# A change to a kernel

A Trainium2 kernel in raw Bass. Each change is traced through the code before it is run; then its result is given, and at the end why.

## The inputs

From the reference program:

~~~python
D_MODEL = 1024
BATCH = 1
SEQ = 512
DEPTH = 2
GRID_W = 64
CTX_LEN = 256
HEAD_DIM = 64
ATTN_DIM = D_MODEL // 2
N_Q_HEADS = ATTN_DIM // HEAD_DIM
N_KV_HEADS = N_Q_HEADS // 4
Q_PER_KV = N_Q_HEADS // N_KV_HEADS
KV_DIM = N_KV_HEADS * HEAD_DIM
GMLP_DIM = D_MODEL - ATTN_DIM
GMLP_GROUP_DIM = 128
N_GMLP_GROUPS = GMLP_DIM // GMLP_GROUP_DIM
CHUNK = 128
MIX_DIM = ATTN_DIM + GMLP_DIM
IN_DIM = ATTN_DIM + 2 * KV_DIM + 2 * GMLP_DIM
FF_DIM = 4 * D_MODEL
Q_BLOCK = 128
ROPE_THETA = 10000.0
EPS = 1e-6
N_MOD = 6
D_MIX = 1024
MLA_HEADS = 6
MLA_Q_RANK = 256
MLA_KV_RANK = 128
MLA_NOPE = 64
MLA_ROPE = 32
MLA_V = 64
POOL_WINDOWS = (2, 4, 8, 16)
POOL_GROUP = 64
POOL_WIDTH = POOL_GROUP * len(POOL_WINDOWS)
FOX_HEADS = 6
FOX_HEAD_DIM = 64
FOX_GATE_BIAS_INIT = 2.0
BLOCK_Q = 128
D_FF = 2816
IN_Q_A = MLA_Q_RANK
IN_KV_A = MLA_KV_RANK
IN_K_ROPE = MLA_ROPE
IN_POOL = POOL_WIDTH
IN_FOX_QKV = 3 * FOX_HEADS * FOX_HEAD_DIM
IN_FOX_F = FOX_HEADS
_drawn_inputs = setup_inputs
def setup_inputs(seed=0):
    out = dict(first_inputs(seed))
    for name, value in second_inputs(seed + 1).items():
        if name != "x":
            out[name + "_2"] = value
    return out
def setup_inputs(seed=0):
    import zlib
    import numpy as np
    out = dict(_drawn_inputs(seed))
    spreads = {}
    factors = {'ctx': 3.222,
     'norm1_g': 4.04,
     'q_norm_g': 8.0,
     'k_norm_g': 8.0,
     'gmlp_norm_g': 6.942,
     'b_spatial': 7.113,
     'norm2_g': 2.79,
     'ffn1_norm_2': 8.0,
     'mix_norm_2': 7.382,
     'q_a_norm_2': 8.0,
     'kv_a_norm_2': 21.626,
     'pool_scale_2': 8.0,
     'ffn2_norm_2': 8.0,
     'final_norm_2': 7.877}
    for name, (base, spread) in spreads.items():
        noise = np.random.default_rng([zlib.crc32(name.encode()), seed]).standard_normal(out[name].shape)
        drawn = base * np.exp(spread * noise) if base else spread * noise
        out[name] = __import__('jax').numpy.asarray(drawn.astype(out[name].dtype))
    for name, factor in factors.items():
        out[name] = (out[name] * factor).astype(out[name].dtype)
    return out
~~~

## The kernel

This version passes the check below. Parts that the changes do not touch are left out, as marked.

~~~python
import math
import numpy as np
import concourse.bass as bass
from concourse import mybir
F32 = mybir.dt.float32
F32R = mybir.dt.float32r
ALU = mybir.AluOpType
ACT = mybir.ActivationFunctionType
AX = mybir.AxisListType
P = 128
D = 1024
KD = D // P
T = 512
C = 256
TT = T // P
CT = C // P
EPS = 1e-6
L = 2
HD = 64
# ... lines 20 to 30 left out
BANK = 512
NEG = -1e38
K_IDENT, K_AVG_D, K_AVG256, K_AVG128, K_AVG64, K_ROT64, K_ROTM, K_MASK = [i * P for i in range(8)]
# ... lines 34 to 71 left out
        for half in range(2):
# ... lines 73 to 79 left out
def build_program(nc, a, out):
    from contextlib import ExitStack
    ctx = ExitStack()
    with ctx:
        slab = ctx.enter_context(nc.sbuf_tensor("slab", [P, 53120], F32))
        at = [nc.sbuf_base - 53120 * 4]
# ... lines 86 to 125 left out
        konst = place("konst", [P, 8 * P])
        rope = place("rope", [P, 2, T])
# ... lines 128 to 151 left out
        ps = ctx.enter_context(nc.psum_tensor("ps", [P, 8 * BANK], F32))
        ident = konst[:, K_IDENT:K_IDENT + P]
        def bank(b, n=BANK):
            return ps[:, b * BANK:b * BANK + n]
        def zt(i, s="lat"):
            if s == "lat":
                return z[:, i * T:(i + 1) * T]
            return z[:, 14 * T + i * C:14 * T + (i + 1) * C]
# ... lines 160 to 164 left out
        W = {"lat": T, "ctx": C}
# ... lines 166 to 177 left out
        S = {n: ctx.enter_context(nc.semaphore(n)) for n in names + dma_names}
# ... lines 179 to 197 left out
            def at(self, name, k):
                return self.base[name] + k
# ... lines 200 to 211 left out
        for l in range(L):
            both = ("lat", "ctx")
            more = both if l < L - 1 else ("lat",)
# ... lines 215 to 248 left out
        lat = ("lat",)
        for l in range(L):
            def half(s, m):
# ... lines 252 to 315 left out
        for st in stages:
# ... lines 317 to 361 left out
        rope_tmp = zt(5)
        def squares(t, s):
            if t in (2, 3):
                return zt(8 + t, s)
            if s == "lat":
                return scr[:, 9472:9984] if t == 1 else scr[:, 8960:9472]
            return scr[:, 256:512] if t == 1 else scr[:, 0:256]
# ... lines 369 to 372 left out
        def q_sums(b, sets, i0, i1):
            nt = TT + CT * ("ctx" in sets)
            return bank(b)[:, 0:8 * nt].rearrange("p (t h) -> p t h", h=8)[:, :, 2 * i0:2 * i1]
        def q_scales(sets, i0, i1):
            nt = TT + CT * ("ctx" in sets)
            return rq[:, 0:nt, 2 * i0:2 * i1]
        def q_scale(st, u):
            hd, qt = unit(st, u)
# ... lines 381 to 443 left out
        def unit(st, u):
            pair, r = divmod(u, 2 * st.nq)
            return 2 * pair + r % 2, r // 2
# ... lines 447 to 450 left out
        def all_groups(st):
            found = []
            for u in range(st.heads * st.nq):
                for kts in key_groups(st, unit(st, u)[1]):
# ... lines 455 to 458 left out
        def copies(st, i, act):
            return sum(on_act(st, j) == act for j in range(i))
        def lag(st):
            return 3 if st.first else 4
        def s_slot(st, u, n):
            b = 2 * (u % 2) if st.first else u % 4
            return ps[:, b * BANK:b * BANK + n]
        def s_depth(st):
            return 2 if st.first else 4
        def prepares(st, u):
            pair, r = divmod(u, 2 * st.nq)
# ... lines 470 to 478 left out
        def q_rows(s, hd):
            r = 64 * (hd % 2)
            q = q_hl[hd % 4]
            return zt(hd // 2, s)[r:r + 64, :], q[r:r + 64, 0:W[s]], q[64 - r:128 - r, 0:W[s]]
# ... lines 483 to 500 left out
        def k_part(s):
            return k_all[:, C:C + T] if s == "lat" else k_all[:, 0:C]
# ... lines 503 to 515 left out
        with nc.Block() as block:
            @block.sync
            def _(sp):
                def load_chunk(st, c, slot, kt, src):
# ... lines 520 to 523 left out
                    dst = w_raw[:, slot, 0:kt * P].rearrange("p (k m) -> p k m", m=P)[:, :, off:off + width]
                    sp.dma_start(dst, src).then_inc(w_loaded[slot], 16)
# ... lines 526 to 551 left out
                for st in stages:
                    if st.kind == "setup":
                        sp.dma_start(konst[:], a["consts"][:, 0:8 * P]).then_inc(S["konst_loaded"], 16)
# ... lines 555 to 587 left out
                    elif st.kind == "linear_z2":
# ... lines 589 to 592 left out
                        for c in range(16):
# ... lines 594 to 617 left out
                            else:
                                t = Z2_TILES[c]
                                c0 = 128 * t if t < 3 else 416 + 128 * (t - 3)
# ... lines 621 to 641 left out
                    elif st.kind == "finish":
# ... lines 643 to 647 left out
                        sp.wait_ge(S["stored"], 16 * TT)
            @block.tensor
            def _(pe):
# ... lines 651 to 678 left out
                def run_linear(st, free, banks, xs, splits=None, inputs=None, sums=False):
# ... lines 680 to 687 left out
                    def first_pair(sets):
                        total = kt_of(st) * (len(sets) if inputs == "h_lo" else 1)
                        together = inputs == "h_lo" and not sums
                        if together:
# ... lines 692 to 694 left out
                            pair_done = product_pair([bank(banks["lat"] + s, W["lat"]) for s in range(2)], kt_of(st), *xs["lat"],
                                                     W["lat"], lambda k: pe.wait_ge(S["h_lo"], st.at("h_lo", k + 1 - total)))
# ... lines 697 to 741 left out
                def sums_of(st, banks, name):
                    if feeds(st):
                        pe.wait_ge(S[name], st.at(name, 7))
                        for n, b in zip(feed_ends[id(st)], banks):
                            if turned_sums(n):
# ... lines 747 to 752 stand in the diff
                        for t in rows:
                            mm = nc.tensor.transpose(bank(y_bank(t, m // 4))[:, (m % 4) * P:(m % 4 + 1) * P],
                                                     y_tile(m)[:, t * P:(t + 1) * P], ident)
                    return mm
                h = {s: (HH[s], HL[s]) for s in W}
# ... lines 758 to 761 left out
                for st in stages:
                    if st.kind == "setup":
# ... lines 764 to 767 left out
                        def turn_x(i0, i1):
                            for i in range(i0, i1):
# ... lines 770 to 776 left out
                        pe.wait_ge(S["x_loaded"], 16 * TT)
# ... lines 778 to 831 left out
                    elif st.kind == "linear_z":
                        def free(c, s):
                            pe.wait_ge(S["z_taken"], c + (st.at("z_taken", 0) + s - 1))
                        def chunk(c, name):
# ... lines 836 to 839 left out
                            return products(bank(up_banks[name] + c % 2, W[name]), c % 2, KD, hi, lo, W[name],
                                            before if c == 0 else None)
                        def g_turn(j):
                            for i, s, t in g_tiles(j, st.more):
                                mm = nc.tensor.transpose(g_bank(i, s)[:, t * P:(t + 1) * P], zt(10 + i, s)[:, t * P:(t + 1) * P], ident)
                            mm.then_inc(S["g_turned"], 1)
                        def g_mix(j):
                            pe.wait_ge(S["g_hat"], st.at("g_hat", j + 1))
                            for i, s, t in g_tiles(j, st.more):
# ... lines 849 to 865 stand in the diff
                        product_pair([bank(c, T) for c in range(2)], KD, hh_lat, hl_lat, T,
                                     lambda k: pe.wait_ge(S["h_lo"], st.at("h_lo", k + 1 - 2 * KD)))
                        for c, name in [(0, "ctx"), (1, "ctx")] + [(c, s) for c in range(2, 14) for s in st.more]:
# ... lines 869 to 872 left out
                            if name != (st.sets if c < 2 else st.more)[-1]:
                                continue
                            mm.then_inc(S["chunk_done"], 1)
                            if c == 2:
                                pe.wait_ge(S["z_taken"], st.at("z_taken", 2))
                                for s, b in (("lat", 2), ("ctx", 3)):
                                    mm = nc.tensor.matmul(bank(b, W[s]), konst[:, K_AVG64:K_AVG64 + P], squares(4, s),
                                                          start=True, stop=True)
                                mm.then_inc(S["k_ms"], 1)
                                for s, b in (("lat", 6), ("ctx", 7)):
                                    for t in range(W[s] // P):
# ... lines 884 to 902 left out
                            if c == 7 and feeds(st):
                                pe.wait_ge(S["q_fin"], st.at("q_fin", 1))
# ... lines 905 to 913 left out
                            if c in (11, 12, 13):
# ... lines 915 to 918 left out
                                pe.wait_ge(S["z_taken"], st.at("z_taken", c))
                                pe.wait_ge(S["q_fin"], st.at("q_fin", c - 10))
# ... lines 921 to 933 stand in the diff
                            pe.wait_ge(S["h_lo"], st.at("h_lo", k + 1 - KD))
                        def mla_query(hd):
# ... lines 936 to 945 left out
                        def fox_values(j):
                            pe.wait_ge(S["z_taken"], st.at("z_taken", 7 + j))
# ... lines 948 to 958 left out
                        for c in range(st.chunks):
                            pe.wait_ge(S["w_lo"], st.chunk0 + c + 1)
                            pe.wait_ge(S["z_taken"], st.at("z_taken", c - 1))
# ... lines 962 to 1021 left out
                    elif st.kind == "linear_r":
                        def taken(c, s):
                            pe.wait_ge(S["r_taken"], c + (st.at("r_taken", 0) + s - 1))
                        if st.group is None:
# ... lines 1026 to 1030 left out
                            for c in range(2):
                                pe.wait_ge(S["w_lo"], st.chunk0 + c + 1)
                                taken(0, c)
                                for k in order:
                                    if c == 0 and k in ao:
                                        pe.wait_ge(S["ao_lo"], st.at("ao_lo", ao.index(k) + 1 - len(ao)))
                                    dst = bank(down_banks["lat"] + c)
# ... lines 1038 to 1046 left out
                        elif tail(st):
                            run_linear(st, taken, down_banks, mid2, inputs="mid_lo", splits=[(0, 2, st.sets)])
                            for c in (2, 4, 6):
                                run_linear(st, taken, down_banks, mid2, splits=[(c, c + 2, st.sets)])
                                if c == 4:
                                    turn_y(st, range(4), range(TT))
# ... lines 1053 to 1058 left out
                            turn_y(st, (7,), (0, 1, 2)).then_inc(S["y_turned"], 1)
                        else:
                            run_linear(st, taken, down_banks, mid1 if st.src == "w_ff2" else mid2, inputs="mid_lo")
# ... lines 1062 to 1068 stand in the diff
                            pe.wait_ge(S["r_const"], 4)
                            pe.wait_ge(S["z_taken"], st.at("z_taken", -1))
                            pe.wait_ge(S["mla_qf"], st.at("mla_qf", 0))
# ... lines 1072 to 1078 left out
                        def scores(u):
                            hd, qt = unit(st, u)
                            n = n_keys(st, qt)
                            if st.at("p_exp", u + 1 - s_depth(st)) > 0:
# ... lines 1083 to 1089 stand in the diff
                                if qt == 0:
                                    pe.wait_ge(S["q_los"], st.at("q_los", hd - 1))
                                    pe.wait_ge(S["k_los"], st.qk.at("k_los", 2 + 2 * (hd // 4)))
                                q = q_hl[hd % 4][:, qt * P:(qt + 1) * P]
                                for c0 in range(0, n, BANK):
                                    c1 = min(n, c0 + BANK)
                                    nc.tensor.matmul(dst[:, c0:c1], q, k_hi[:, hd // 4, c0:c1], start=True, stop=False)
                                    mm = nc.tensor.matmul(dst[:, c0:c1], q, k_lo[hd // 4][:, c0:c1], start=False, stop=True)
                            else:
                                if qt == 0:
# ... lines 1100 to 1114 left out
                        def turn_p(v):
                            pe.wait_ge(S["p_norm"], st.at("p_norm", v + 1))
                            p = att_p(st, v, n_keys(st, unit(st, v)[1]))
# ... lines 1118 to 1128 left out
                        def values(v):
                            hd, qt = unit(st, v)
                            pair = hd // 2
                            done = sum(w <= v for w, _ in groups)
                            for act in (True, False):
# ... lines 1134 to 1142 stand in the diff
                            for kt in range(nk):
                                for r in range(2):
# ... lines 1145 to 1148 left out
                                    else:
                                        c0 = kt * P + 64 * r
                                        val = zt(11 + (hd - MLA_H) // 2)[:, c0:c0 + 64]
                                    mm = nc.tensor.matmul(pair_bank(st, pair)[64 * r:64 * r + 64, qt * P:(qt + 1) * P], val,
                                                          att_pt(st, v - 1 + r, kt * P, (kt + 1) * P), start=(kt == 0),
                                                          stop=(kt == nk - 1))
                            mm.then_inc(S["pv_done"], 1)
# ... lines 1156 to 1161 stand in the diff
                                values(u - lag(st) - 2)
                    elif st.kind == "finish":
                        pe.wait_ge(S["sumsq"], st.at("sumsq", 0))
                        for t in range(TT):
                            mm = nc.tensor.matmul(bank(y_bank(3, 1))[:, Y_SUMS + t:Y_SUMS + t + 1], sq_sum2[:, t * P:(t + 1) * P],
                                                  konst[:, K_AVG_D:K_AVG_D + 1], start=True, stop=True)
# ... lines 1168 to 1171 left out
            def _(act):
                def split(g, slot, kt, width=None):
# ... lines 1174 to 1178 left out
                    turn = turns(g, slot)
                    act.wait_ge(w_loaded[slot], turn)
# ... lines 1181 to 1184 left out
                def root(dst, src):
                    return nc.scalar.activation(dst, src, ACT.Sqrt, bias=eps_col[:, 0:1])
                def deferred_root(st):
                    use_table(ACT.Sqrt)
                    act.wait_ge(S["sum_ready"], st.at("sum_ready", 1))
                    root(rstd2, bank(4)).then_inc(S["root_ready"], 1)
# ... lines 1191 to 1198 left out
                def prepare(qk, s, hd):
                    if s == "lat":
                        act.wait_ge(S["q_fin"], qk.at("q_fin", 2 + hd // 2))
                    else:
                        act.wait_ge(S["z_taken"], qk.at("z_taken", 11 + hd // 2))
# ... lines 1204 to 1215 left out
                for st in stages:
                    if st.kind == "setup":
# ... lines 1218 to 1241 left out
                        def take_x(i0, i1):
                            for i in range(i0, i1):
                                act.wait_ge(S["x_turned"], i + 1)
                                t, k0 = i // 2, 4 * (i % 2)
                                dst = x_lat[:, k0:k0 + 4, t * P:(t + 1) * P] if t < TT else \
# ... lines 1247 to 1259 left out
                        hi_copy(mask_r[:], konst[:, K_MASK:K_MASK + P]).then_inc(S["r_const"], 1)
# ... lines 1261 to 1266 left out
                        act.wait_ge(S["x_copied"], 2 * TT)
                        square_x("lat", 0)
                        take_x(2 * TT, 2 * (TT + CT))
                        act.wait_ge(S["x_copied"], 2 * (TT + CT))
                        square_x("ctx", KD)
                    elif st.kind == "norm":
                        use_table(ACT.Sqrt)
                        act.wait_ge(S["sum_ready"], st.at("sum_ready", 1))
                        if st.compact:
                            n = sum(W[s] // P for s in st.sets)
                            root(rs_cols(st.sets), bank(0)[:, 0:n]).then_inc(S["root_ready"], 1)
# ... lines 1278 to 1288 left out
                    elif st.kind == "linear_z2":
                        deferred_root(st)
                        mx = st.mixer
                        for c in range(st.chunks):
# ... lines 1293 to 1296 left out
                            if 1 <= c <= 3:
                                act.wait_ge(S["z_taken"], st.at("z_taken", c))
                                nc.scalar.activation(mla_sq[c - 1], zt(Z2_TILES[c - 1]), ACT.Square).then_inc(S["mla_sq"], 1)
                            if c == 3:
                                act.wait_ge(S["mla_ms"], mx.at("mla_ms", 1))
                                root(mla_rs[1], bank(5)).then_inc(S["mla_root"], 1)
                            if c == 5:
                                act.wait_ge(S["mla_ms"], mx.at("mla_ms", 2))
                                root(mla_rs[0], bank(4)).then_inc(S["mla_root"], 1)
# ... lines 1306 to 1340 left out
                    elif st.kind == "linear_z":
# ... lines 1342 to 1352 left out
                        for c in range(st.chunks):
                            split(st.chunk0 + c + 2, c % 2, KD if c < 12 else next_kt(st))
                            if c == 3:
                                act.wait_ge(S["k_ms"], st.at("k_ms", 1))
                                root(k_rs["lat"], bank(2))
                                root(k_rs["ctx"], bank(3, C)).then_inc(S["k_root"], 1)
# ... lines 1359 to 1373 left out
                            if t <= 4:
# ... lines 1375 to 1378 left out
                                for name in sets:
                                    o = nc.scalar.activation(squares(t, name), bank(up_banks[name] + c % 2, W[name]), ACT.Square)
                            o.then_inc(S["z_taken"], 1)
# ... lines 1382 to 1387 left out
                            if c in (8, 9):
                                kv = c - 8
                                act.wait_ge(S["q_fin"], st.at("q_fin", 1))
# ... lines 1391 to 1397 stand in the diff
                                    prepare(st, "ctx" if "ctx" in st.more else "lat", hd)
                        for i0, i1, b in ((0, 3, 2), (3, 4, 6)):
                            act.wait_ge(S["q_ms"], st.at("q_ms", 1 + i0 // 3))
                            root(q_scales(st.more, i0, i1), q_sums(b, st.more, i0, i1)).then_inc(S["q_root"], 1)
                    elif st.kind == "linear_r":
                        def pair(c, nkt):
                            for s in range(2):
                                split(c + (st.chunk0 + 2 + s), s, nkt)
                                if st.prep:
# ... lines 1407 to 1428 left out
                    elif st.kind == "linear_sqrelu":
                        def pair(c, nkt):
                            for s in range(2):
# ... lines 1432 to 1439 left out
                                for name in st.sets:
                                    dst = m1h_lat if name == "lat" else m1h_ctx
# ... lines 1442 to 1500 left out
                    elif st.kind == "finish":
                        use_table(ACT.Sqrt)
                        act.wait_ge(S["sum_ready"], st.at("sum_ready", 1))
                        root(rs_col[:, 0:TT], bank(y_bank(3, 1))[:, Y_SUMS:Y_SUMS + TT]).then_inc(S["root_ready"], 1)
# ... lines 1505 to 1510 left out
            def _(dve):
                chain = [0]
                def link(ins):
                    chain[0] += 1
                    ins.then_inc(S["dve_chain"], 1)
                    dve.wait_ge(S["dve_chain"], chain[0])
# ... lines 1517 to 1523 left out
                def deferred_rstd(st):
                    dve.wait_ge(S["root_ready"], st.at("root_ready", 1))
                    nc.vector.reciprocal(rstd2, rstd2).then_inc(S["rstd_ready"], 1)
# ... lines 1527 to 1556 left out
                def add_biases():
                    while due:
# ... lines 1559 to 1569 left out
                        nc.vector.tensor_tensor(
                            mod_cols(l, blk)[:, :, 0:conds], sums[:, :, 0:conds],
                            bmod[:, 48 * l + 4 * blk:48 * l + 4 * blk + 4].unsqueeze(2).to_broadcast([P, 4, conds]), ALU.add
                            ).then_inc(S["madd"], 1)
                        if (l, blk) in ((0, 9), (1, 3), (1, 9)):
                            dve.wait_ge(S["madd"], n + 2)
                            link(gain(l, 0 if blk == 3 else 1, conds))
                def low(dst, src, hi):
                    return nc.vector.tensor_tensor(dst, src, hi.bitcast(F32), ALU.subtract)
# ... lines 1579 to 1582 left out
                def prepare2(st, n, hd):
                    for j, (x, hi, lo) in enumerate(split2_of(hd)):
                        dve.wait_ge(S["q_his"], n + j)
                        low(lo, x, hi).then_inc(S["q_los"], 1)
                    if MLA_H <= hd < MLA_H + 4:
                        o = bias_rows(hd)[0]
# ... lines 1589 to 1598 stand in the diff
                    if st.kind == "setup":
                        nc.vector.memset(eps_col[:], EPS)
# ... lines 1601 to 1606 left out
                        for i in range(2):
                            nc.vector.tensor_tensor(sel_b[64 * i:64 * i + 64, 0:FOX_H],
                                                    konst[64 * i:64 * i + 64, K_IDENT + 64 * i:K_IDENT + 64 * i + FOX_H],
                                                    konst[64 * i:64 * i + 64, K_IDENT + 64 * i + 32:K_IDENT + 64 * i + 32 + FOX_H],
                                                    ALU.add).then_inc(S["r_const"], 1)
                        dve.wait_ge(S["rows_copied"], 2)
                        link(nc.vector.tensor_scalar(pc[:, R_QK:R_QK + 2], pc[:, R_QK:R_QK + 2], HD ** -0.5, None, ALU.mult))
# ... lines 1614 to 1617 left out
                        def sum_squares(s, n0):
                            for m in range(KD):
                                dve.wait_ge(S["x_sq"], n0 + m + 1)
                                if m == 0:
                                    nc.vector.tensor_copy(sq_sum[s], x_square(n0)[:, 0:W[s]]).then_inc(S["x_sum"], 1)
# ... lines 1623 to 1633 left out
                    elif st.kind == "norm":
                        add_biases()
                        def rstd(s):
# ... lines 1637 to 1639 left out
                            nc.vector.reciprocal(rs, rs).then_inc(S["rstd_ready"], 1)
# ... lines 1641 to 1653 left out
                        if st.compact:
                            dve.wait_ge(S["root_ready"], st.at("root_ready", 1))
                            nc.vector.reciprocal(rs_cols(st.sets), rs_cols(st.sets)).then_inc(S["rs_col"], 1)
                            dve.wait_ge(S["rs_col"], st.at("rs_col", 1))
                            for i, (s, t) in enumerate([(s, t) for s in st.sets for t in range(W[s] // P)]):
                                nc.vector.tensor_scalar(rs_diag[s][:, t * P:(t + 1) * P], ident, rs_col[:, i:i + 1], float(D),
                                                        ALU.mult, ALU.mult).then_inc(S["rs_diag"], 1)
# ... lines 1661 to 1667 left out
                        for i, (m, s) in enumerate(items):
                            if i == KD and not st.compact:
                                rstd("ctx")
                            if st.to_h:
# ... lines 1672 to 1675 left out
                                nc.vector.scalar_tensor_tensor(norm_tmp[i % 2][:, 0:W[s]], X[s][:, m, :], st.a_col(s, m),
                                                               rs_home(st, s), ALU.mult, ALU.mult).then_inc(S["norm_t"], 1)
# ... lines 1678 to 1681 left out
                    elif st.kind == "linear_z":
# ... lines 1683 to 1695 left out
                        def g_rstd(j):
                            n = len(g_tiles(j, st.more))
                            dve.wait_ge(S["g_root"], st.at("g_root", j + 1))
                            link(nc.vector.reciprocal(grs[:, 0:n, :], grs[:, 0:n, :]))
                            nc.vector.scalar_tensor_tensor(gmu[:, 0:n, :], mv[:, 0:n, 0:1], -1.0, grs[:, 0:n, :], ALU.mult, ALU.mult
                                                           ).then_inc(S["g_rs"], 1)
                        def gated(j):
                            dve.wait_ge(S["g_mixed"], st.at("g_mixed", j + 1))
                            dve.wait_ge(S["z_taken"], st.at("z_taken", 8 + 2 * j))
                            for g in (2 * j, 2 * j + 1):
                                for s in st.more:
                                    nt = W[s] // P
                                    o = nc.vector.scalar_tensor_tensor(
# ... lines 1709 to 1711 left out
                                        ws_bias[:, g:g + 1, :].to_broadcast([P, nt, P]), ALU.mult, ALU.add)
                                link(o)
# ... lines 1714 to 1726 stand in the diff
                                add_biases()
                        half = len(g_tiles(0, st.more)) // 2
                        for c in range(st.chunks):
                            add_pieces(st, c)
                            split(st.chunk0 + c + 2, c % 2, KD if c < 12 else next_kt(st))
                            if c == 4:
                                dve.wait_ge(S["k_root"], st.at("k_root", 1))
                                nc.vector.reciprocal(k_rs["lat"], k_rs["lat"])
                                nc.vector.reciprocal(k_rs["ctx"], k_rs["ctx"]).then_inc(S["k_rs"], 1)
                                dve.wait_ge(S["k_rs"], st.at("k_rs", 1))
                                gk = pc[:, R_QK + 2 + st.l:R_QK + 3 + st.l]
                                nc.vector.scalar_tensor_tensor(zt(4), zt(4), gk, k_rs["lat"], ALU.mult, ALU.mult
                                                               ).then_inc(S["k_n"], 1)
                                nc.vector.scalar_tensor_tensor(k_part("ctx"), zt(4, "ctx"), gk, k_rs["ctx"], ALU.mult, ALU.mult
                                                               ).then_inc(S["k_n"], 1)
                                modulation_done(0, 7)
                            if c == 5:
                                dve.wait_ge(S["rope_loaded"], 16)
                                dve.wait_ge(S["g_turned"], st.at("g_turned", 1))
# ... lines 1746 to 1752 stand in the diff
                            if c == 8:
                                dve.wait_ge(S["ws_loaded"], st.at("ws_loaded", 80))
                                gated(0)
                            if c == 9:
                                modulation_done(2, 7)
                                dve.wait_ge(S["g_turned"], st.at("g_turned", 2))
                                g_stats(1, 0, half)
                                lower_k(st, 0)
                            if c == 10:
# ... lines 1762 to 1781 stand in the diff
                        mx = st.mixer
                        u2 = z[:, 3 * T:5 * T].rearrange("p (j t) -> p j t", j=2)
                        ft = zt(15)[0:FOX_H, :]
                        def normed(k, r, rs):
                            nc.vector.scalar_tensor_tensor(zt(k), zt(k), pc[:, r:r + 1], rs, ALU.mult, ALU.mult
                                                           ).then_inc(S["mla_n"], 1)
                        def rope_query(hd):
# ... lines 1789 to 1794 left out
                            link(nc.vector.scalar_tensor_tensor(mla_tb[64:96, :], b[96:128, :], Q_SCALE2, rope[96:128, 1, :],
                                                                ALU.mult, ALU.mult))
                            x = mla_qt[hd][64:96, :]
                            link(nc.vector.scalar_tensor_tensor(x, b[64:96, :], Q_SCALE2, rope[64:96, 0, :], ALU.mult, ALU.mult))
                            nc.vector.tensor_tensor(x, x, mla_tb[64:96, :], ALU.add).then_inc(S["mla_qf"], 1)
# ... lines 1800 to 1804 left out
                        for c in range(st.chunks):
                            if c < 14:
                                split(st.chunk0 + c + 2, c % 2, KD, z2_width(st, c + 2))
                            if c < len(Z2_TILES):
                                dve.wait_ge(S["chunk_done"], st.chunk0 + c + 1)
                                t = Z2_TILES[c]
                                if 5 <= t < 8:
                                    nc.vector.scalar_tensor_tensor(zt(t), bank(c % 2), HD ** -0.5, rstd2, ALU.mult, ALU.mult
                                                                   ).then_inc(S["z_taken"], 1)
                                else:
                                    nc.vector.tensor_tensor(zt(t), bank(c % 2), rstd2, ALU.mult).then_inc(S["z_taken"], 1)
                            else:
                                nc.vector.memset(marks[:, 0:1], 0.0).then_inc(S["z_taken"], 1)
                            if c == 3:
                                dve.wait_ge(S["z_taken"], st.at("z_taken", 4))
# ... lines 1820 to 1829 left out
                            if c == 5:
# ... lines 1831 to 1834 left out
                                nc.vector.tensor_tensor(x, x, mla_tb[64:96, :], ALU.add).then_inc(S["mla_kr"], 1)
# ... lines 1836 to 1868 left out
                    elif st.kind == "linear_r":
                        add_biases()
                        def pair(c, nkt):
                            for s in range(2):
# ... lines 1873 to 1893 left out
                                if st.prep:
# ... lines 1895 to 1897 left out
                                    nc.vector.tensor_scalar(prep_tmp[s], tile_of(x_lat, c + s), pc[:, bass.ds(c + (r + s), 1)],
                                                            None, ALU.mult).then_inc(S["norm_t"], 1)
# ... lines 1900 to 1931 left out
                    elif st.kind == "linear_glu":
                        if st.group == 0:
                            deferred_rstd(st)
                        def pair(i, nkt):
# ... lines 1936 to 1939 left out
                            nc.vector.tensor_tensor(glu_gate, bank(0), rstd2, ALU.mult).then_inc(S["gate_taken"], 1)
                            split(g0 + 3, 1, nkt)
                            dve.wait_ge(S["chunk_done"], g0 + 2)
                            nc.vector.tensor_tensor(glu_up, bank(1), rstd2, ALU.mult).then_inc(S["up_taken"], 1)
# ... lines 1944 to 1946 left out
                            nc.vector.tensor_tensor(glu_t, glu_up, glu_silu, ALU.mult).then_inc(S["t_ready"], 1)
# ... lines 1948 to 1952 left out
                    elif st.kind == "attention":
# ... lines 1954 to 1960 left out
                        for u in range(U + lag(st) + 3):
                            if u < U:
                                n = n_keys(st, unit(st, u)[1])
                                i = u % (lag(st) + 1)
                                dve.wait_ge(S["s_ready"], st.at("s_ready", u + 1))
# ... lines 1966 to 1972 stand in the diff
                            if 1 <= u <= U:
                                v = u - 1
                                i = v % (lag(st) + 1)
                                dve.wait_ge(S["p_exp"], st.at("p_exp", u))
                                nc.vector.reciprocal(rinv[:, i:i + 1], rsum[:, i:i + 1]).then_inc(S["p_inv"], 1)
# ... lines 1978 to 1991 left out
                            if u < U and prepares(st, u):
# ... lines 1993 to 1995 left out
                                else:
                                    n_prep += 2
# ... lines 1998 to 2005 stand in the diff
                        lower_out(st.heads // 2 - 1)
                    elif st.kind == "finish":
                        dve.wait_ge(S["root_ready"], st.at("root_ready", 1))
                        nc.vector.reciprocal(rs_col[:, 0:TT], rs_col[:, 0:TT]).then_inc(S["rs_col"], 1)
                        dve.wait_ge(S["rs_col"], st.at("rs_col", 1))
                        for t in range(TT):
                            dve.wait_ge(S["y_turned"], st.at("y_turned", int(t == TT - 1)))
                            nc.vector.tensor_scalar(z[:, 4096 + t * D + 512:4096 + (t + 1) * D], bank(y_bank(t, 1)), rs_col[:, t:t + 1],
                                                    None, ALU.mult).then_inc(S["y_scaled"], 1)
            @block.gpsimd
            def _(pool):
                chain = [0]
                def link(ins):
                    chain[0] += 1
                    ins.then_inc(S["pool_chain"], 1)
                    pool.wait_ge(S["pool_chain"], chain[0])
# ... lines 2022 to 2031 left out
                nc.gpsimd.memset(marks[:, 3:4], 0.0).then_inc(S["z_taken"], 2)
# ... lines 2033 to 2036 left out
                for st in stages:
# ... lines 2038 to 2048 left out
                    elif st.kind == "attention":
                        for v in range(st.heads * st.nq):
# ... lines 2051 to 2054 left out
                            nc.gpsimd.tensor_scalar(pr, pr, rinv[:, i:i + 1], 0.0, ALU.mult, ALU.add).then_inc(S["p_norm"], 1)
# ... lines 2056 to 2066 left out
                    elif st.kind == "linear_z2":
# ... lines 2068 to 2073 left out
                        pool.wait_ge(S["z_taken"], st.at("z_taken", 6))
# ... lines 2075 to 2102 left out
~~~

## The check

Each version is built for the chip and then run in the instruction-level simulator with its race detector on. The run must end, and the outputs must be finite and agree with the reference within bounds. A version can fail by a data race, a semaphore race, a deadlock, NaN or inf, wrong values, a read of memory that it has not written, or a refusal by the build. The simulator fills memory that was never written with NaN and refuses most reads of bytes that still belong to an earlier tile. The race detector takes semaphore waits and drains, with what follows from them, as order. Queue order serves between TensorE's matmuls and transposes, except in the row-tile case below; on another engine it does not order a compute instruction's write after an earlier compute instruction's read, whatever the distance. It also counts as data races, when nothing orders them, two engines on one PSUM bank and 32-partition quadrant, reads included; two matmuls from different row tiles of one tiling mode into one bank and quadrant; and two Pool instructions in which different Q7 cores both read or both write the same 16 partitions, the cores being counted from each operand's start partition. A wait on an engine's compute instruction covers its earlier compute instructions. Most reads of SBUF or PSUM bytes last written under another tensor's name are refused, padding included.

## Change 1, to the kernel above

~~~diff
--- before.py
+++ after.py
@@ -747,6 +747,17 @@
                                 turn_sums(st, n, name)
                             else:
                                 column_sums(n, b)
+                def rotate(i):
+                    nc.tensor.matmul(bank(7), konst[:, K_ROT64:K_ROT64 + P], zt(i), start=True, stop=True
+                                     ).then_inc(S["q_rot"], 1)
+                def q_squares(qk, b, i0, i1):
+                    for s in qk.more:
+                        for t in range(W[s] // P):
+                            for i in range(i0, i1):
+                                c0 = 8 * (t + TT * (s == "ctx")) + 2 * i
+                                mm = nc.tensor.matmul(bank(b)[:, c0:c0 + 2], squares(i, s)[:, t * P:(t + 1) * P],
+                                                      konst[:, K_AVG64:K_AVG64 + P:HD], start=True, stop=True)
+                    mm.then_inc(S["q_ms"], 1)
                 def turn_y(st, tiles, rows):
                     for m in tiles:
                         pe.wait_ge(S["y_ready"], st.at("y_ready", m + 1))
@@ -849,17 +860,6 @@
                                 mm = nc.tensor.matmul(g_bank(i, s)[:, t * P:(t + 1) * P], zt(10 + i, s)[:, t * P:(t + 1) * P],
                                                       ws_t[:, i, :], start=True, stop=True)
                             mm.then_inc(S["g_mixed"], 1)
-                        def rotate(i):
-                            nc.tensor.matmul(bank(7), konst[:, K_ROT64:K_ROT64 + P], zt(i), start=True, stop=True
-                                             ).then_inc(S["q_rot"], 1)
-                        def q_squares(b, i0, i1):
-                            for s in st.more:
-                                for t in range(W[s] // P):
-                                    for i in range(i0, i1):
-                                        c0 = 8 * (t + TT * (s == "ctx")) + 2 * i
-                                        mm = nc.tensor.matmul(bank(b)[:, c0:c0 + 2], squares(i, s)[:, t * P:(t + 1) * P],
-                                                              konst[:, K_AVG64:K_AVG64 + P:HD], start=True, stop=True)
-                            mm.then_inc(S["q_ms"], 1)
                         for c in range(2):
                             pe.wait_ge(S["w_lo"], st.chunk0 + c + 1)
                             free(c, 0)
@@ -921,13 +921,9 @@
                                 rotate(c - 11)
                             if c == 13:
                                 pe.wait_ge(S["gm_t"], st.at("gm_t", 4))
-                                q_squares(2, 0, 3)
+                                q_squares(st, 2, 0, 3)
                         if feeds(st):
                             column_sums(3, 3)
-                        pe.wait_ge(S["z_taken"], st.at("z_taken", 14))
-                        pe.wait_ge(S["q_fin"], st.at("q_fin", 4))
-                        rotate(3)
-                        q_squares(6, 3, 4)
                     elif st.kind == "linear_z2":
                         mx = st.mixer
                         def h_ready(k):
@@ -1062,7 +1058,7 @@
                         sums_of(st, (2, 6), "r_taken")
                     elif st.kind == "attention":
                         if st.first:
-                            pe.wait_ge(S["z_taken"], st.at("z_taken", 0))
+                            pe.wait_ge(S["z_taken"], st.at("z_taken", -1))
                             pe.wait_ge(S["gm_t"], st.at("gm_t", 0))
                             pe.wait_ge(S["v_copied"], st.at("v_copied", 0))
                         else:
@@ -1083,7 +1079,7 @@
                                 pe.wait_ge(S["p_exp"], st.at("p_exp", u + 1 - s_depth(st)))
                             dst = s_slot(st, u, n)
                             if st.first and u == 1:
-                                pe.wait_ge(S["q_root"], st.at("q_root", -1))
+                                pe.wait_ge(S["q_root"], st.qk.at("q_root", 1))
                                 if st.l == 0:
                                     pe.wait_ge(S["madd"], 5)
                             if st.first:
@@ -1134,9 +1130,10 @@
                                 n = "pt_act" if act else "pt_dve"
                                 if copies(st, done, act):
                                     pe.wait_ge(S[n], st.at(n, copies(st, done, act)))
-                            if st.first and pair == 0 and qt == 0:
-                                pe.wait_ge(S["q_fin"], st.at("q_fin", 0))
-                                pe.wait_ge(S["q_root"], st.at("q_root", 0))
+                            if st.first and pair < 2 and qt == 0:
+                                pe.wait_ge(S["q_root"], st.qk.at("q_root", 2))
+                                if pair == 1:
+                                    pe.wait_ge(S["q_fin"], st.qk.at("q_fin", 5))
                             if qt == 0 and st.at("ao_lo", pair - 1) > 0:
                                 pe.wait_ge(S["ao_lo"], st.at("ao_lo", pair - 1))
                             nk = n_keys(st, qt) // P
@@ -1156,6 +1153,12 @@
                         for u in range(U + lag(st) + 2):
                             if u < U:
                                 scores(u)
+                            if st.first and st.last_keys and u == 1:
+                                pe.wait_ge(S["z_taken"], st.qk.at("z_taken", 14))
+                                q_squares(st.qk, 6, 3, 4)
+                            if st.first and st.last_keys and u == 3:
+                                pe.wait_ge(S["q_fin"], st.qk.at("q_fin", 4))
+                                rotate(3)
                             if 0 <= u - lag(st) < U:
                                 turn_p(u - lag(st))
                             if u - lag(st) - 2 >= 0 and (u - lag(st)) % 2:
@@ -1391,7 +1394,7 @@
                                 for half in range(2):
                                     hi_copy(k_hi[64 * half:64 * half + 64, kv, :], k_all[64 * kv:64 * kv + 64, :]
                                             ).then_inc(S["k_his"], 1)
-                            if c == 13:
+                            if c == 12:
                                 if feeds(st):
                                     act.wait_ge(S["fd_free"], 16)
                                 for hd in range(2):
@@ -1589,10 +1592,21 @@
                         dve.wait_ge(S["o_zero"], st.at("o_zero", hd - MLA_H + 1))
                         low(split2(hd)[2][o + 32:o + 32 + FOX_H], zt(15)[0:FOX_H, :], fox_cr[0:FOX_H, :]
                             ).then_inc(S["c_lo"], 1)
-                def lower_k(qk, kv):
+                def turn(qk, i, n, dst):
+                    dve.wait_ge(S["q_rot"], qk.at("q_rot", n + 1))
+                    if n:
+                        dve.wait_ge(S["q_fin"], qk.at("q_fin", n))
+                    link(nc.vector.tensor_tensor(rope_tmp, bank(7), rope[:, 1, :], ALU.mult))
+                    link(nc.vector.tensor_tensor(zt(i), zt(i), rope[:, 0, :], ALU.mult))
+                    nc.vector.tensor_tensor(dst, zt(i), rope_tmp, ALU.add).then_inc(S["q_fin"], 1)
+                def q_reciprocals(qk, i0, i1):
+                    dve.wait_ge(S["q_root"], qk.at("q_root", 1 + i0 // 3))
+                    x = q_scales(qk.more, i0, i1)
+                    nc.vector.reciprocal(x, x).then_inc(S["q_rs"], 1)
+                def lower_k(qk, kv, halves=(0, 1)):
                     own = slice(64 * kv, 64 * kv + 64)
                     dve.wait_ge(S["k_his"], qk.at("k_his", 2 * kv + 2))
-                    for half in range(2):
+                    for half in halves:
                         low(k_lo[kv][64 * half:64 * half + 64, :], k_all[own, :], k_hi[own, kv, :]
                             ).then_inc(S["k_los"], 1)
                 for st in stages:
@@ -1714,13 +1728,6 @@
                                 for s in st.more:
                                     o = nc.vector.tensor_tensor(zt(6 + g, s), zt(10 + g, s), zt(6 + g, s), ALU.mult)
                                 o.then_inc(S["gm_t"], 1)
-                        def turn(i, n, dst, st=st):
-                            dve.wait_ge(S["q_rot"], st.at("q_rot", n + 1))
-                            if n:
-                                dve.wait_ge(S["q_fin"], st.at("q_fin", n))
-                            link(nc.vector.tensor_tensor(rope_tmp, bank(7), rope[:, 1, :], ALU.mult))
-                            link(nc.vector.tensor_tensor(zt(i), zt(i), rope[:, 0, :], ALU.mult))
-                            nc.vector.tensor_tensor(dst, zt(i), rope_tmp, ALU.add).then_inc(S["q_fin"], 1)
                         def modulation_done(n, b):
                             if feeds(st):
                                 due.append((feed_ends[id(st)][n], b))
@@ -1746,7 +1753,7 @@
                                 g_stats(0, 0, half)
                             if c == 6:
                                 g_stats(0, half, 2 * half)
-                                turn(4, 0, k_part("lat"))
+                                turn(st, 4, 0, k_part("lat"))
                             if c == 7:
                                 g_rstd(0)
                                 modulation_done(1, 7)
@@ -1762,20 +1769,14 @@
                                 g_stats(1, half, 2 * half)
                             if c == 11:
                                 g_rstd(1)
-                                turn(0, 1, zt(0))
+                                turn(st, 0, 1, zt(0))
                             if c == 12:
                                 gated(1)
-                                turn(1, 2, zt(1))
+                                turn(st, 1, 2, zt(1))
                             if c == 13:
-                                turn(2, 3, zt(2))
                                 for hd in range(2):
                                     prepare(st.at("q_his", hd + 1), "ctx" if "ctx" in st.more else "lat", hd)
-                        for i0, i1 in ((0, 3), (3, 4)):
-                            dve.wait_ge(S["q_root"], st.at("q_root", 1 + i0 // 3))
-                            x = q_scales(st.more, i0, i1)
-                            nc.vector.reciprocal(x, x).then_inc(S["q_rs"], 1)
-                            if i0 == 0:
-                                turn(3, 4, zt(3))
+                        q_reciprocals(st, 0, 3)
                         modulation_done(3, 3)
                     elif st.kind == "linear_z2":
                         deferred_rstd(st)
@@ -1966,7 +1967,9 @@
                                 o = nc.vector.tensor_reduce(nmax[:, i:i + 1], s_slot(st, u, n), AX.X, ALU.max, negate=True)
                                 if st.first:
                                     if u == 0:
-                                        dve.wait_ge(S["q_rs"], st.at("q_rs", 0))
+                                        dve.wait_ge(S["q_rs"], st.qk.at("q_rs", 1))
+                                    if unit(st, u)[0] == 6 and unit(st, u)[1] == 0:
+                                        dve.wait_ge(S["q_rs"], st.qk.at("q_rs", 2))
                                     link(o)
                                     o = nc.vector.tensor_tensor(nmax[:, i:i + 1], nmax[:, i:i + 1], q_scale(st, u), ALU.mult)
                                 o.then_inc(S["s_max"], 1)
@@ -1998,8 +2001,15 @@
                                     prepare2(st, st.at("q_his", n_prep - 1), prepares(st, u))
                             if not st.first and u in (3, 4):
                                 split(st.chunk0 + u - 3, u - 3, KD)
-                            if st.first and st.last_keys and u == 2:
-                                lower_k(st.qk, 1)
+                            if st.first and st.last_keys:
+                                if u == 1:
+                                    turn(st.qk, 2, 3, zt(2))
+                                if u == 2:
+                                    q_reciprocals(st.qk, 3, 4)
+                                if u == 3:
+                                    turn(st.qk, 3, 4, zt(3))
+                                if u in (4, 5):
+                                    lower_k(st.qk, 1, (u - 4,))
                             v = u - lag(st) - 3
                             if 0 <= v < U - 1 and pair_ends(st, v):
                                 lower_out(v // (2 * st.nq))
~~~

### Trace

1. Hunks in order.
   - PE: `rotate` (bank 7, `q_rot`) and `q_squares` (bank b, `q_ms`) move out of `linear_z`; `q_squares` gains `qk`.
   - PE `linear_z` tail: `rotate(3)`, `q_squares(6, 3, 4)` and the waits on `z_taken` 14 and `q_fin` 4 are removed.
   - PE attention entry: `z_taken` wait goes from `at(0)` to `at(-1)`.
   - PE `scores`, u == 1: `q_root` is counted from `st.qk`.
   - PE `values`: pairs 0 and 1 wait on `q_root` 2; pair 1 also on `q_fin` 5.
   - PE loop: `q_squares(st.qk, 6, 3, 4)` after scores(1), `rotate(3)` after scores(3).
   - ACT: `prepare` of heads 0 and 1 moves from c == 13 to c == 12.
   - DVE: `turn` and `q_reciprocals` become shared and `lower_k` gains `halves`; `turn(2,3)`, the second reciprocal, `turn(3,4)` and the split `lower_k` go to attention u = 1, 2, 3, 4/5; `q_rs` waits become 1, and 2 at head 6.

2. Do the semaphore values still match? `linear_z` has 14 chunks; the removed wait asked for `z_taken` 14, and `prepare` for ctx asks for `11 + hd // 2`, so chunk 10+i yields `zt(i)`. Then `st.at("z_taken", -1)` in the following stage is 13 of 14. `q_fin` runs 1 (k), 2, 3, 4, 5 for `zt(0)` to `zt(3)`. `q_rot` 4 is `rotate(2)`, and 5 is `rotate(3)`. These agree with `turn(2,3)` and `turn(3,4)`, provided the counts remain charged to `qk`; that table is left out.

3. Is there a cycle? ACT, still in `linear_z`, waits on `q_ms` 2, which PE now raises after scores(1).
   - scores(1) waits on `q_root` 1, which ACT raises first, from `q_ms` 1 at PE c == 13. Its `p_exp` wait is at 1+1-2 = 0.
   - In layer 0 it also waits on `madd` 5, from DVE's `modulation_done(3, 3)`, which follows `q_reciprocals(st, 0, 3)` on `q_root` 1.
   - PE then waits on `z_taken` 14 (ACT c == 13, earlier in ACT's stream), raises `q_ms` 2, and ACT reaches its first exp.
   - DVE u=1 needs `s_ready` 2 and `p_exp` 1; ACT's exp needs `s_max` 1. Then `turn(2,3)` gives `q_fin` 4.
   - scores(3) needs `p_exp` 2, from `s_max` 2, issued before that turn. Then `rotate(3)` passes on `q_fin` 4, and DVE's u=3 turn passes on `q_rot` 5.
   The chain advances.

4. Banks 6 and 7: `q_squares` writes bank 6, ACT's root reads it, then `q_root` 2. `rotate(3)` overwrites bank 7 after `q_fin` 4, the end of the prior read. `pe.wait_ge(S["q_fin"], st.qk.at("q_fin", 5))` holds pair 1, and `q_root` 2 holds pair 0. `pair_bank` is left out; if pair 0 is bank 6 and pair 1 bank 7, these are sufficient.

5. Is `zt(11)`, the squares of tile 3, still whole when read late? ACT issues no attention exp before its wait on `q_ms` 2, so no exp output can land there first. `zt(5)` as `rope_tmp` is used at u=1 and 3; every DVE link inside `turn` is waited. Other users of those bytes in attention are left out.

6. Queries: `prepare` on lat waits on `q_fin` `2 + hd // 2`: head 4 asks 4, head 6 asks 5, both from DVE u=1 and u=3. At ACT c == 12 heads 0 and 1 ask `q_fin` 2, given by `turn(0,1)` at DVE c == 11. `fd_free` 16 is asked one trip earlier in layer 0; its producer is left out. Head 6 scale: `q_reciprocals(3,4)` at u=2 precedes its first use at u = 12 or later. `lower_k(…,1)` gives `k_los` 4 by u=5, before head 4 at u = 8 or 16.

7. Weakened entry wait: does any score write touch the bank of chunk 13 before ACT has read it? Chunk products go to `bank(up_banks[name] + c % 2, W[name])`. Chunks 0 and 1 of lat are produced in `bank(c)`, banks 0 and 1, so the formula gives `up_banks["lat"]` = 0. Chunk 13 of lat is thus in bank 1. ACT reads it at its trip c = 13, as in `nc.scalar.activation(squares(t, name), bank(up_banks[name] + c % 2, …)`, and then raises `z_taken` to 14.

   `s_slot` for `st.first` and u=0 gives b = 0 and columns 0 to n. `scores` issues `for c0 in range(0, n, BANK)`; with n = C + T = 768 the second trip writes columns 512 to 767, which is bank 1.

8. Is n = 768 at u=0? `n_keys` is left out. The slots for `st.first` are two banks apart, `2 * (u % 2)`, and `k_all` holds C+T columns, so n above 512 occurs. The first-mixer branch issues just `k_hi` and `k_lo` products and DVE reduces the slot directly: no mask term is there, while the `r_const` wait covering the mask belongs to the other branch. Unmasked attention points to all 768 keys at every qt. In layer 1 `more` is ("lat",), so its first attention stage is lat and head 0 has this n. If layer 0's ctx stage sees just 256 keys, it stays in bank 0 and is clean.

9. Does another wait of scores(0) cover ACT's read of chunk 13?
   - `gm_t` comes from DVE's `gated(1)` at c == 12, which waits on `z_taken` 10.
   - `q_los` comes from DVE's `prepare` at c == 13, which waits on `q_his`; ACT now raises that at c == 12, before taking chunk 13. Formerly it came at c == 13, after that read.
   - `k_los` 2 is from DVE c == 9.
   - `q_root` 1, which lies after ACT's whole loop, is waited on only at u == 1. So is `z_taken` 14.
   - PE's c == 13 block waits on `z_taken` 13.
   - DVE's weight split at c == 13 can depend on ACT's split, which ACT issues before its take.
   No printed line orders ACT's bank 1 read before PE's write. The Trainium skill's PSUM page states that a TensorE write and a ScalarE access on one bank and quadrant at once is a collision. PE queue order does not help against ACT.

10. Weighing: the counts and the new dependency chain close. The one open access is scores(0) in layer 1 writing bank 1 while ACT may still be reading chunk 13 there, with the ordering wait placed after scores(1). It rests on n above 512 at u=0, which the unmasked branch and two-bank slots support but no printed line fixes. The forecast is a data race on PSUM bank 1; the residual chance of passing is that `n_keys` is at most 512 for the first unit.

Verdict before the run: it fails with a data race (chance of passing: 27 in 100).

### Result

The version failed with a data race.

~~~text
PsumBankConflict: PSUM bank conflict (core 0): PE WRITE(ps) and the earlier Activation READ(ps) both use PSUM bank 1, partitions 0-31, and nothing orders them: the earlier instruction is Activation instruction #590 and engine PE is only synchronized with Activation instructions through #588.
Prior Instruction I-13498 : ACT Activation wait:S[gm_t]>=6 out=[dt.float32@z_64_set+5632:[[10752, 128], [1, 512]]] in=[dt.float32@ps_set+512:[[4096, 128], [1, 512]], 0, 1, 0] func=ActivationFunctionType.Square  update:S[z_taken]++1
Current Instruction I-5732 :  PE Matmult out=[dt.float32@ps_set+512:[[4096, 128], [1, 256]]] in=[dt.float32r@k_hi_65_set+512:[[1536, 128], [1, 256]], dt.float32r@q_hl0_68_set:[[512, 128], [1, 128]]] start_tensor_calc=True stop_tensor_calc=False tile_size=(128, 128) tile_position=(0, 0) 
~~~

## Trying a fix

Steps 7 and 9 found it. Activation #590 is the `Square` into `zt(11)`, reading chunk 13 from bank 1; PE, ordered only through #588, writes columns 512 to 767 there in `scores(0)`. Entry must wait for `z_taken` 14: count -1 stops at chunk 12.

~~~diff
--- before.py
+++ after.py
@@ -1059,5 +1059,5 @@
                     elif st.kind == "attention":
                         if st.first:
-                            pe.wait_ge(S["z_taken"], st.at("z_taken", -1))
+                            pe.wait_ge(S["z_taken"], st.at("z_taken", 0))
                             pe.wait_ge(S["gm_t"], st.at("gm_t", 0))
                             pe.wait_ge(S["v_copied"], st.at("v_copied", 0))
~~~

The increment to 14 sits on the chunk's last Activation, so both reads of bank 1 end before PE's first score. No cycle appears: ACT raises it before it waits on `q_ms` 2, and chunk 13 needs nothing from attention. The deferred squares, turns and low halves stay. The remaining risk is a second fault in layer 1, such as a left-out user of `zt(5)` or a different `pair_bank`. Chance of passing: 85 in 100.

The patched version passed the check.

The pass confirms that the restored entry count orders ACT's last read before PE's first score; the version was not run on a chip. It cures the fault, and the deferred squares and turns stay. It gives up `scores(0)`'s bank 0 trip running beside that read. "Entry must wait" is too strong: a wait before the `c0` = 512 trip would order the bank 1 write too. "Both reads" rests on left-out lines.

## Why change 1 failed

The deciding rule is the check's: two engines on one PSUM bank and quadrant need an order from a semaphore wait or a drain, reads included. The Trainium skill's PSUM page agrees: the collision raises an error and spoils the read.

Before the change three printed routes gave that order: PE's wait on `z_taken` 14 at the end of `linear_z`, the entry wait on all 14 chunks, and `q_his` through DVE's `q_los`. The change moved the first behind `scores(1)`, lowered the second to 13 chunks, and raised the `q_his` of heads 0 and 1 before the read.

A chip is therefore exposed whenever the two accesses overlap (not run).

The trace in hindsight. Step 7 put both accesses on bank 1, and step 9 showed that the `z_taken` wait and the `q_his` route no longer covered the read. The run bears both out.

Step 8 inferred `n` = 768 because `n_keys` is left out. The message settles that unit 0 of layer 1 has keys past column 511: it shows 256 columns at `k_hi+512`.

The patched version's pass supports step 3's account of the chain, and found no fault in what steps 4 and 5 left open, `pair_bank` and the other users of `zt(5)`. It does not print those lines.

To carry over. When a change lowers, moves or removes a wait, or moves an increment ahead of a bank access that it used to follow, list every wait that covered that access and see whether one still does. Do this for each bank that the other engine's later accesses span, including the second bank of a slot wider than 512 columns.
